# PEER sample-token replication: building h_rep with a VectorE block transpose and ScalarE copies instead of TensorE matmuls through PSUM

A Trainium2 kernel in raw Bass, reviewed for correctness before it was run.

## The reference

~~~python
import jax, jax.numpy as jnp
from jax import lax
import numpy as np
D_MODEL = 1024
BATCH = 1
SEQ = 256
DEPTH = 2
DEC_BATCH = 8
DEC_SEQ = 4
PAST_LEN = 2048
PAGE_SIZE = 128
GLA_HEADS = 4
GLA_DK = D_MODEL // 2
GLA_DV = D_MODEL
GLA_HDK = GLA_DK // GLA_HEADS
GLA_HDV = GLA_DV // GLA_HEADS
GLA_GATE_RANK = 16
GLA_TAU = 16.0
GLA_CHUNK = 64
GLA_SPLITS = [GLA_DK, 2 * GLA_DK, 2 * GLA_DK + GLA_DV, 2 * GLA_DK + 2 * GLA_DV]
GLA_IN = 2 * GLA_DK + 2 * GLA_DV + GLA_GATE_RANK
D_RNN = 1280
RG_BLOCKS = 8
RG_BLOCK = D_RNN // RG_BLOCKS
CONV_W = 4
RG_C = 8.0
PEER_HEADS = 8
PEER_NKEYS = 128
PEER_N = PEER_NKEYS * PEER_NKEYS
PEER_DQ = 256
PEER_DHALF = PEER_DQ // 2
PEER_TOPK = 16
PEER_TOKEN_BLOCK = 256
EPS = 1e-6
N_GLA = (DEPTH + 1) // 2
N_RG = DEPTH // 2
kernel_name = 'hybrid_gla_rglru_peer_step'
def rms_norm(x, gain):
    xf = x.astype(jnp.float32)
    y = xf * lax.rsqrt(jnp.mean(xf * xf, axis=-1, keepdims=True) + EPS)
    return (y * gain.astype(jnp.float32)).astype(x.dtype)
def gla_mixer(h, s0, w_in, w_gate2, b_gate, onorm_g, w_out):
    B, L, _ = h.shape
    f32 = jnp.float32
    q, k, v, g, lr = jnp.split(h @ w_in, GLA_SPLITS, axis=-1)
    log_a = jax.nn.log_sigmoid((lr @ w_gate2 + b_gate).astype(f32)) / GLA_TAU
    def heads(t, d):
        return t.astype(f32).reshape(B, L, GLA_HEADS, d).transpose(0, 2, 1, 3)
    q = heads(q, GLA_HDK) * (GLA_HDK ** -0.5)
    k = heads(k, GLA_HDK)
    v = heads(v, GLA_HDV)
    log_a = heads(log_a, GLA_HDK)
    C = min(GLA_CHUNK, L)
    n = -(-L // C)
    pad = n * C - L
    def to_chunks(t):
        t = jnp.pad(t, ((0, 0), (0, 0), (0, pad), (0, 0)))
        return t.reshape(B, GLA_HEADS, n, C, t.shape[-1]).transpose(2, 0, 1, 3, 4)
    causal = jnp.tril(jnp.ones((C, C), dtype=bool))
    def chunk_step(S, blk):
        qi, ki, vi, ai = blk
        b = jnp.cumsum(ai, axis=2)
        qd = qi * jnp.exp(b)
        kd = ki * jnp.exp(-b)
        scores = jnp.where(causal, jnp.einsum('bhtd,bhsd->bhts', qd, kd), 0.0)
        o = jnp.einsum('bhts,bhsv->bhtv', scores, vi) + jnp.einsum('bhtd,bhdv->bhtv', qd, S)
        b_end = b[:, :, -1, :]
        k_end = ki * jnp.exp(b_end[:, :, None, :] - b)
        S = S * jnp.exp(b_end)[..., None] + jnp.einsum('bhsd,bhsv->bhdv', k_end, vi)
        return S, o
    S, o = lax.scan(chunk_step, s0.astype(f32), (to_chunks(q), to_chunks(k), to_chunks(v), to_chunks(log_a)))
    o = o.transpose(1, 2, 0, 3, 4).reshape(B, GLA_HEADS, n * C, GLA_HDV)[:, :, :L]
    o = rms_norm(o, onorm_g)
    o = o.transpose(0, 2, 1, 3).reshape(B, L, GLA_DV) * jax.nn.silu(g.astype(f32))
    return o.astype(h.dtype) @ w_out, S.astype(s0.dtype)
def rglru_mixer(h, start, h0, conv0, w_in, conv_w, conv_b, w_a, b_a, w_x, b_x, lam, w_out):
    B, L, _ = h.shape
    f32 = jnp.float32
    y_br, x_br = jnp.split(h @ w_in, [D_RNN], axis=-1)
    xc = jnp.concatenate([conv0.astype(x_br.dtype), x_br], axis=1)
    xconv = conv_b + sum(xc[:, j:j + L] * conv_w[j] for j in range(CONV_W))
    new_conv = xc[:, L:]
    xf = xconv.astype(f32)
    xb = xf.reshape(B, L, RG_BLOCKS, RG_BLOCK)
    gate_r = jax.nn.sigmoid(jnp.einsum('blni,nio->blno', xb, w_a.astype(f32)).reshape(B, L, D_RNN) + b_a)
    gate_i = jax.nn.sigmoid(jnp.einsum('blni,nio->blno', xb, w_x.astype(f32)).reshape(B, L, D_RNN) + b_x)
    log_a = -RG_C * gate_r * jax.nn.softplus(-lam.astype(f32))
    reset = ((start + jnp.arange(L)) == 0)[None, :, None]
    a = jnp.where(reset, 0.0, jnp.exp(log_a))
    mult = jnp.where(reset, 1.0, jnp.sqrt(-jnp.expm1(2.0 * log_a)))
    bx = mult * gate_i * xf
    def combine(left, right):
        return (left[0] * right[0], right[0] * left[1] + right[1])
    a_cum, b_cum = lax.associative_scan(combine, (a, bx), axis=1)
    hs = a_cum * h0.astype(f32)[:, None, :] + b_cum
    out = (hs * jax.nn.gelu(y_br.astype(f32))).astype(h.dtype) @ w_out
    return out, hs[:, -1].astype(h0.dtype), new_conv.astype(conv0.dtype)
def peer_mixer(h, w_q, sub_keys, u_tab, v_tab):
    B, L, D = h.shape
    T = B * L
    nb = -(-T // PEER_TOKEN_BLOCK)
    xt = jnp.pad(h.reshape(T, D), ((0, nb * PEER_TOKEN_BLOCK - T), (0, 0))).reshape(nb, PEER_TOKEN_BLOCK, D)
    f32 = jnp.float32
    def block(xb):
        tb = xb.shape[0]
        q = (xb @ w_q).astype(f32).reshape(tb, PEER_HEADS, 2, PEER_DHALF)
        s = jnp.einsum('thpd,hpnd->thpn', q, sub_keys.astype(f32))
        s_top, i_top = lax.top_k(s, PEER_TOPK)
        cand = (s_top[:, :, 0, :, None] + s_top[:, :, 1, None, :]).reshape(tb, PEER_HEADS, PEER_TOPK * PEER_TOPK)
        cidx = (i_top[:, :, 0, :, None] * PEER_NKEYS + i_top[:, :, 1, None, :]).reshape(tb, PEER_HEADS, PEER_TOPK * PEER_TOPK)
        best, pos = lax.top_k(cand, PEER_TOPK)
        idx = jnp.take_along_axis(cidx, pos, axis=-1)
        g = jax.nn.softmax(best, axis=-1)
        act = jax.nn.gelu(jnp.einsum('thkd,td->thk', u_tab[idx], xb).astype(f32))
        wgt = (g * act).astype(xb.dtype)
        return jnp.einsum('thk,thkd->td', wgt, v_tab[idx])
    out = lax.map(block, xt).reshape(nb * PEER_TOKEN_BLOCK, D)[:T]
    return out.reshape(B, L, D)
def trunk(x, c, start, gla_s0, rg_h0, rg_conv0, p):
    B = x.shape[0]
    gla_new, rg_h_new, rg_conv_new = [], [], []
    cond = jax.nn.silu(c)
    for i in range(DEPTH):
        mod = (cond @ p['ada_w'][i] + p['ada_b'][i]).astype(x.dtype).reshape(B, 6, D_MODEL)
        sh1, sc1, g1, sh2, sc2, g2 = [mod[:, j, None, :] for j in range(6)]
        hm = rms_norm(x, p['norm_mix_g'][i]) * (1 + sc1) + sh1
        j = i // 2
        if i % 2 == 0:
            mixed, s_new = gla_mixer(hm, gla_s0[j], p['gla_w_in'][j], p['gla_w_gate2'][j], p['gla_b_gate'][j],
                                     p['gla_onorm_g'][j], p['gla_w_out'][j])
            gla_new.append(s_new)
        else:
            mixed, h_new, conv_new = rglru_mixer(hm, start, rg_h0[j], rg_conv0[j], p['rg_w_in'][j], p['rg_conv_w'][j],
                                                 p['rg_conv_b'][j], p['rg_w_a'][j], p['rg_b_a'][j], p['rg_w_x'][j],
                                                 p['rg_b_x'][j], p['rg_lambda'][j], p['rg_w_out'][j])
            rg_h_new.append(h_new)
            rg_conv_new.append(conv_new)
        x = x + g1 * mixed
        hm = rms_norm(x, p['norm_ffn_g'][i]) * (1 + sc2) + sh2
        x = x + g2 * peer_mixer(hm, p['peer_w_q'][i], p['peer_sub_keys'][i], p['peer_u'][i], p['peer_v'][i])
    y = rms_norm(x, p['final_norm_g'])
    return y, jnp.stack(gla_new), jnp.stack(rg_h_new), jnp.stack(rg_conv_new)
def setup_inputs(seed: int = 0) -> dict:
    key = jax.random.key(seed)
    ks = iter(jax.random.split(key, 40))
    f32 = jnp.float32
    def nrm(shape, scale):
        return jax.random.normal(next(ks), shape, f32) * scale
    def gain(shape):
        return 1.0 + nrm(shape, 0.01)
    lam_u = jax.random.uniform(next(ks), (N_RG, D_RNN), f32, 0.9, 0.999)
    lam_p = lam_u ** (1.0 / RG_C)
    rg_lambda = jnp.log(lam_p) - jnp.log1p(-lam_p)
    return {
        'x_prompt': nrm((BATCH, SEQ, D_MODEL), 1.0),
        'x_sample': nrm((DEC_BATCH, DEC_SEQ, D_MODEL), 1.0),
        'c_prompt': nrm((BATCH, D_MODEL), 1.0),
        'c_sample': nrm((DEC_BATCH, D_MODEL), 1.0),
        'state_gla': nrm((N_GLA, DEC_BATCH, GLA_HEADS, GLA_HDK, GLA_HDV), 1.0),
        'state_rglru_h': nrm((N_RG, DEC_BATCH, D_RNN), 0.5),
        'state_rglru_conv': nrm((N_RG, DEC_BATCH, CONV_W - 1, D_RNN), 1.0),
        'ada_w': nrm((DEPTH, D_MODEL, 6 * D_MODEL), 0.5 * D_MODEL ** -0.5),
        'ada_b': nrm((DEPTH, 6 * D_MODEL), 0.01),
        'norm_mix_g': gain((DEPTH, D_MODEL)),
        'norm_ffn_g': gain((DEPTH, D_MODEL)),
        'gla_w_in': nrm((N_GLA, D_MODEL, GLA_IN), D_MODEL ** -0.5),
        'gla_w_gate2': nrm((N_GLA, GLA_GATE_RANK, GLA_DK), GLA_GATE_RANK ** -0.5),
        'gla_b_gate': nrm((N_GLA, GLA_DK), 0.01),
        'gla_onorm_g': gain((N_GLA, GLA_HDV)),
        'gla_w_out': nrm((N_GLA, GLA_DV, D_MODEL), GLA_DV ** -0.5),
        'rg_w_in': nrm((N_RG, D_MODEL, 2 * D_RNN), D_MODEL ** -0.5),
        'rg_conv_w': nrm((N_RG, CONV_W, D_RNN), CONV_W ** -0.5),
        'rg_conv_b': nrm((N_RG, D_RNN), 0.01),
        'rg_w_a': nrm((N_RG, RG_BLOCKS, RG_BLOCK, RG_BLOCK), RG_BLOCK ** -0.5),
        'rg_b_a': nrm((N_RG, D_RNN), 0.01),
        'rg_w_x': nrm((N_RG, RG_BLOCKS, RG_BLOCK, RG_BLOCK), RG_BLOCK ** -0.5),
        'rg_b_x': nrm((N_RG, D_RNN), 0.01),
        'rg_lambda': rg_lambda,
        'rg_w_out': nrm((N_RG, D_RNN, D_MODEL), D_RNN ** -0.5),
        'peer_w_q': nrm((DEPTH, D_MODEL, PEER_HEADS * PEER_DQ), D_MODEL ** -0.5),
        'peer_sub_keys': nrm((DEPTH, PEER_HEADS, 2, PEER_NKEYS, PEER_DHALF), PEER_DHALF ** -0.5),
        'peer_u': nrm((DEPTH, PEER_N, D_MODEL), D_MODEL ** -0.5),
        'peer_v': nrm((DEPTH, PEER_N, D_MODEL), 0.5),
        'final_norm_g': gain((D_MODEL,)),
    }
def reference(x_prompt, x_sample, c_prompt, c_sample, state_gla, state_rglru_h, state_rglru_conv,
              ada_w, ada_b, norm_mix_g, norm_ffn_g, gla_w_in, gla_w_gate2, gla_b_gate, gla_onorm_g, gla_w_out,
              rg_w_in, rg_conv_w, rg_conv_b, rg_w_a, rg_b_a, rg_w_x, rg_b_x, rg_lambda, rg_w_out,
              peer_w_q, peer_sub_keys, peer_u, peer_v, final_norm_g):
    p = dict(ada_w=ada_w, ada_b=ada_b, norm_mix_g=norm_mix_g, norm_ffn_g=norm_ffn_g,
             gla_w_in=gla_w_in, gla_w_gate2=gla_w_gate2, gla_b_gate=gla_b_gate, gla_onorm_g=gla_onorm_g,
             gla_w_out=gla_w_out, rg_w_in=rg_w_in, rg_conv_w=rg_conv_w, rg_conv_b=rg_conv_b, rg_w_a=rg_w_a,
             rg_b_a=rg_b_a, rg_w_x=rg_w_x, rg_b_x=rg_b_x, rg_lambda=rg_lambda, rg_w_out=rg_w_out,
             peer_w_q=peer_w_q, peer_sub_keys=peer_sub_keys, peer_u=peer_u, peer_v=peer_v,
             final_norm_g=final_norm_g)
    dt = x_prompt.dtype
    gla0 = jnp.zeros((N_GLA, BATCH, GLA_HEADS, GLA_HDK, GLA_HDV), state_gla.dtype)
    h0 = jnp.zeros((N_RG, BATCH, D_RNN), state_rglru_h.dtype)
    conv0 = jnp.zeros((N_RG, BATCH, CONV_W - 1, D_RNN), state_rglru_conv.dtype)
    y_prompt, gla_p, h_p, conv_p = trunk(x_prompt, c_prompt.astype(dt), 0, gla0, h0, conv0, p)
    y_sample, gla_s, h_s, conv_s = trunk(x_sample, c_sample.astype(x_sample.dtype), PAST_LEN,
                                         state_gla, state_rglru_h, state_rglru_conv, p)
    return (y_prompt, y_sample, gla_p, gla_s, h_p, h_s, conv_p, conv_s)
_drawn_inputs = setup_inputs
def setup_inputs(seed=0):
    import zlib
    import numpy as np
    out = dict(_drawn_inputs(seed))
    spreads = {}
    factors = {'norm_mix_g': 4.28,
     'norm_ffn_g': 36.24,
     'gla_b_gate': 8.0,
     'gla_onorm_g': 33.163,
     'rg_b_a': 42.868,
     'rg_b_x': 31.961,
     'final_norm_g': 32.801,
     'rg_conv_b': 4.758}
    for name, (base, spread) in spreads.items():
        noise = np.random.default_rng([zlib.crc32(name.encode()), seed]).standard_normal(out[name].shape)
        drawn = base * np.exp(spread * noise) if base else spread * noise
        out[name] = __import__('jax').numpy.asarray(drawn.astype(out[name].dtype))
    for name, factor in factors.items():
        out[name] = (out[name] * factor).astype(out[name].dtype)
    return out
~~~

## The kernel before

This version passed the check below.

Parts that the change does not touch are left out, as marked.

~~~python
from contextlib import ExitStack
import concourse.bass as bass
from concourse import mybir
F32 = mybir.dt.float32
F32R = mybir.dt.float32r
U32 = mybir.dt.uint32
F16 = mybir.dt.float16
ALU = mybir.AluOpType
ACT = mybir.ActivationFunctionType
AX_X = mybir.AxisListType.X
P = 128
D = 1024
KD = D // P
SEQ = 256
NB, NT = 8, 4
T = SEQ + NB * NT
NSEQ = 1 + NB
EPS = 1e-6
HEADS, HDV = 4, 256
CH = 64
NCH = SEQ // CH
TAU = 16.0
RANK = 16
DR = 1280
RT = DR // P
PH, TOPK, NKEY = 8, 16, 128
SLOTS = PH * TOPK
TOKS = 4
LATE = SEQ // TOKS
EARLY = NKEY - LATE
POOL_LOWS = 52
POOL_ALL = POOL_LOWS + LATE
PICKS = PH // 4 * TOPK
EXP_AT = (15, 35, 47)
W_SCALE = 32768.0
GRING = 3
GUSES = [len(range(b, 2 * PICKS, GRING)) for b in range(GRING)]
def spread(first, step):
    at = {}
    for n in range(PICKS):
        at.setdefault(first + n * step // 4, []).append(n)
    return at
DOT_AT, DOT_SUM_AT = spread(3, 7), spread(4, 7)
MIX_SCALE_AT, MIX_ADD_AT = spread(62, 7), spread(63, 7)
SGELU_AT, SPROD_AT = 59, 60
LOWEST = -3.0e38
RING = 4
FOLDS = {1: tuple((0, kk) for kk in range(1, KD - 2)), 2: ((0, 1), (2, 3), (4, 5))}
FOLDS[3], FOLDS[4] = FOLDS[1], FOLDS[2]
FOLD_BEFORE = {n: sum(len(FOLDS[m]) for m in range(1, n)) for n in FOLDS}
STATES_FIRST, STATES_AFTER = 3, 3
PAR_COLS = {}
_at = 0
for _name, _n in (("ada_b", 96), ("mix_g", 16), ("ffn_g", 16), ("final_g", 8), ("b_gate", 4), ("onorm_g", 2),
                  ("lam", RT), ("b_a", RT), ("b_x", RT), ("conv_w", 4 * RT), ("conv_b", RT)):
    PAR_COLS[_name] = (_at, _at + _n)
    _at += _n
PAR_N = _at
CON_COLS = {}
_at = 0
for _name, _n in (("ident", 128), ("iota", 128), ("keep", T), ("causal", CH), ("sample_causal", 32), ("seq_mask", NB)):
    CON_COLS[_name] = (_at, _at + _n)
    _at += _n
CON_N = _at
GATE_PAIRS = [[(0, 0), (1, 0), (0, 1), (1, 1), (2, 1), (1, 2), (2, 2), (3, 2)],
              [(2, 3), (3, 3), (4, 3), (3, 4), (4, 4)]]
SEGMENTS = [("ada_a", 16, "raw"), ("gla_in", 24, "split"), ("gla_out", 8, "split"),
            ("wq0", 16, "split"), ("uv0", 256, "split"), ("rg_in", 20, "split"),
            ("rg_out", 8, "split"), ("wq1", 16, "split"), ("uv1", 256, "split")]
ADA_ORDER = (1, 0, 2, 3, 4, 6, 7, 5, 8, 9, 10, 11)
GAP_SLOTS = {5: (11520, 12544, 13568, 14592, 16640, 17664, 19200, 6912),
# ... lines 72 to 74 left out
UV_ADA, UV_ADA_AT = 7, 8
MIX_ADA = {j: [] for j in range(24)}
for _a in range(24):
    MIX_ADA[_a // 4 * 3 + max(0, _a % 4 - 1)].append(16 + _a)
MIX_ITEMS = []
for _c in range(24):
    MIX_ITEMS += [("w", _c)] + [("ada", _a) for _a in MIX_ADA[_c]]
MIX_AT = {item: at for at, item in enumerate(MIX_ITEMS)}
RG_PLAN = [("w", _c) for _c in range(13)] + [("g", 0)] + [("w", _c) for _c in range(13, 17)] + [("g", 1)]
RG_PLAN += [("w", _c) for _c in range(17, 20)]
RG_ITEMS = ([("w", _c) for _c in range(15)] + [("g", _c) for _c in range(4)] + [("w", _c) for _c in range(15, 19)]
            + [("g", _c) for _c in range(4, 8)] + [("w", 19)])
RG_AT = {item: at for at, item in enumerate(RG_ITEMS)}
ADA_BANK = (0, 1, 2, 3, 2)
FIRST_SQUARES = {3: (0, 1, 2), 5: (3, 4, 5), 7: (6, 7)}
MIX_ROW = {7: (2, 0), 9: (2, 1), 13: (3, 0), 15: (3, 1), 18: (4, 0), 19: (4, 1)}
MIX_MODS = {10: 2, 16: 3, 20: 4}
STREAM, SPLIT, LOWS, BANKED, RAW = {}, {}, {}, {}, {}
# ... lines 93 to 108 left out
def build_step(nc, xt, ct, par, con, ada, gla_in, w_lr, w_gate2, gla_out, wq, keys, u_tab, u_rows, v_tab, rg_in, gates,
               rg_out, rg_tail, gla_state, h_state, conv_state,
               y_out, gla_p_out, gla_s_out, h_out, conv_p_out, conv_s_out):
    with ExitStack() as ctx:
        def sb(name, shape, dt=F32):
            return ctx.enter_context(nc.sbuf_tensor(name, shape, dt))
        def sem(name):
            return ctx.enter_context(nc.semaphore(name))
# ... lines 117 to 124 left out
        oh_eq = sb("oh_eq", [P, TOKS, NKEY], F16)
        sel_w = sb("sel_w", [P, SEQ])
        mod = sb("mod", [P, 2, 6, KD, NSEQ])
        parm = sb("parm", [P, PAR_N])
# ... lines 129 to 134 left out
        x_keep = nc.dram_tensor("x_keep", [P, KD, T], F32).ap()
# ... lines 136 to 147 left out
        acts = area(0, NKEY, SEQ)
        h_rep, mix_acc = area(32768, D), area(32768, D)
        picked = [area(33792 + D * b, D) for b in range(GRING)]
        v_rows = v_tab.rearrange("l i j d -> (l i j) d")
# ... lines 152 to 198 left out
        HALF = RT // 2
        HG_POOL = 5
# ... lines 201 to 234 left out
        pu = ctx.enter_context(nc.psum_tensor("pu", [P, 4, 512], F32))
        pm = ctx.enter_context(nc.psum_tensor("pm", [P, 4, 512], F32))
# ... lines 237 to 242 left out
        GAP_BANK = {5: 2, 6: 3, 7: 3, 8: 3, 9: 2, 10: 3, 11: 2}
# ... lines 244 to 321 left out
        LOW_BEFORE = {"gla_in": 0, "gla_out": KD, "wq0": 2 * KD, "rg_in": 3 * KD, "rg_out": 4 * KD, "wq1": 5 * KD}
        HIGH_BEFORE = {"gla_in": 0, "gla_out": KD + 1, "wq0": 2 * KD + 2, "rg_in": 3 * KD + 3, "rg_out": 4 * KD + 4,
                       "wq1": 5 * KD + 4}
        TR = [("v0", 0, 2), ("v0", 1, 3), ("v0", 2, 0), ("v0", 3, 1), ("ke", 0, 2), ("kes", 0, 3), ("ke", 1, 0), ("ke", 2, 1),
              ("ke", 3, 3), ("v1", 0, 2), ("vs", 0, 3), ("v1", 1, 2), ("v1", 2, 3), ("v1", 3, 2)]
        TR_KE_LAST, TR_VS = 8, 10
        TR_AFTER = {4: 1, 5: 2, 6: 3, 7: 4, 8: 6, 9: 5, 10: 9, 11: 10, 12: 11, 13: 13}
        O_BANK = [3, 2, 3, 2]
        OG_ORDER = [0, 2, 1, 3, 4, 5, 6, 7]
        OG_AT = [OG_ORDER.index(kk) for kk in range(KD)]
        NORM_OF = {0: "gla_in", 1: "wq0", 2: "rg_in", 3: "wq1"}
# ... lines 333 to 336 left out
        GATE_OUTS = [3, 5]
# ... lines 338 to 368 left out
        def _(sp_):
# ... lines 370 to 486 left out
            for two in range(KD // 2):
                sp_.wait_ge(out_ready, 2 * two + 2)
                sp_.dma_start(y_out[:, 2 * two:2 * two + 2, :], hid[:, 2 * two:2 * two + 2, :]).then_inc(y_done, 16)
            sp_.wait_ge(y_done, 16 * KD // 2)
        @block.gpsimd
        def _(pool):
            def fold_squares(n):
                for at, (a, b) in enumerate(FOLDS[n]):
                    pool.wait_ge(sq_ready, n * KD + b + 1)
                    if at and FOLDS[n][at - 1][0] == a:
                        pool.wait_ge(sq_added, FOLD_BEFORE[n] + at)
                    pool.tensor_tensor(hid[:, a, :], hid[:, a, :], hid[:, b, :], ALU.add).then_inc(sq_added, 1)
            def norm_samples(n, lay, j_shift):
                h_s = hid[:, :, SEQ:T].rearrange("p k (b t) -> p k b t", b=NB)
# ... lines 501 to 515 left out
                pool.tensor_tensor(hid_lo[:, :, SEQ:T], hid[:, :, SEQ:T], hid_hi[:, :, SEQ:T].bitcast(F32),
                                   ALU.subtract).then_inc(smp_low, 1)
            def peer_pool(lay):
                m0, g0 = SPLIT[f"uv{lay}"], lay * LATE
                pool.wait_ge(hl_ready, LOW_BEFORE[f"wq{lay}"] + KD)
                pool.wait_ge(smp_low, 2 + 2 * lay)
                pool.wait_ge(x_out, 16 * (lay + 1))
                if lay == 0:
# ... lines 524 to 643 left out
        def _(act):
# ... lines 645 to 658 left out
            def ada_half(g, half, acc):
                if half == 0:
                    act.wait_ge(raw_used, KD * (g + 1))
                if g or half:
                    act.wait_ge(ada_tr, 2 * g + half)
                act.activation(ada_row[:], acc[:, half * P:half * P + P], ACT.Copy).then_inc(ada_row_ready, 1)
            def ada_bias(g, turned):
                act.wait_ge(ada_tr, 2 * g + 2)
# ... lines 667 to 679 left out
            def high(s4, s2, full):
                act.wait_ge(raw_full[s4], full)
                act.activation(w_hi[:, s2, :], raw[:, s4, :], ACT.Copy).then_inc(hi_done, 1)
            def project(name, dest, after, gaps):
                total, m0, n0 = counts[name], SPLIT[name], STREAM[name]
                gap_half(gaps[0], 0)
                def group(i, first, halves=0):
                    for s in range(2 if first else 0, 4):
                        act.wait_ge(split_used, i * 4 + (m0 + s - 1))
                        if not (first and s < 2):
                            act.activation(dest[:, i * 4 + (s - 2), :], pu[:, (s - 2) % 4, 0:T], ACT.Copy).then_inc(pu_evac, 1)
                        high(s, s % 2, i * 16 + (n0 // RING + 1) * 16)
                        if halves and s + halves < 2 * len(gaps):
                            gap_half(gaps[(s + halves) // 2], (s + halves) % 2)
                group(0, True, -1)
                if total > 4:
                    group(1, False, 3)
                    with act.Fori(2, total // 4) as i:
                        group(i, False)
                for s in range(2):
                    act.wait_ge(split_used, m0 + total - 1 + s)
                    act.activation(dest[:, total - 2 + s, :], pu[:, 2 + s, 0:T], ACT.Copy).then_inc(pu_evac, 1)
                    slot, full = u_load(after, s)
                    high(slot, s, full)
# ... lines 704 to 720 left out
            def square(n, kk):
                if n:
                    act.wait_ge(x_ready, (n - 1) * KD + kk + 1)
                act.activation(hid[:, kk, :], x[:, kk, :], ACT.Square).then_inc(sq_ready, 1)
            def norm_high(n, lay, j_shift):
                for kk in range(KD):
                    if kk == (1 if n else 2):
                        act.wait_ge(smp_ready, n + 1)
                        act.activation(hid_hi[:, :, SEQ:T], hid[:, :, SEQ:T], ACT.Copy).then_inc(hh_ready, 1)
                    act.wait_ge(hid_ready, n * KD + kk + 1)
                    act.activation(hid_hi[:, kk, 0:SEQ], hid[:, kk, 0:SEQ], ACT.Identity,
                                   bias=mod[:, lay, j_shift, kk, 0:1]).then_inc(hh_ready, 1)
            def out_ahead(name):
# ... lines 734 to 748 left out
                    square(n, kk)
            def peer(lay):
                project(f"wq{lay}", qp, lay, (11,) if lay else (5, 6))
                if lay == 0:
                    act.wait_ge(gla_p_done, 16)
                    act.wait_ge(st_out, 16 * NB)
                else:
                    act.wait_ge(outs_done, 16 * 3)
                for n in range(9):
                    act.wait_ge(s_ready, lay * 9 + n + 1)
                    act.activation(scor[n // 4][:, 4 * (n % 4):4 * (n % 4) + 4, :],
                                   pm[:, n % 4, :].rearrange("p (a n) -> p a n", a=4), ACT.Copy).then_inc(s_evac, 1)
                act.wait_ge(hrep_ready, lay + 1)
                for half in range(2):
                    last = act.activation(h_rep[:, half * 512:half * 512 + 512], pm[:, 1 + half, :], ACT.Copy)
                last.then_inc(hrep_done, 1)
                name = f"uv{lay}"
                m0, g0 = SPLIT[name], lay * LATE
                full0 = (STREAM[name] // RING + 1) * 16
                def gelu(tile, s):
                    act.activation(acts[:, bass.ds(tile, 1), :], pu[:, s % 4, 0:SEQ].unsqueeze(1),
                                   ACT.Gelu_apprx_tanh).then_inc(pu_evac, 1)
                def gelu_in_place(s):
                    act.activation(pu[:, s % 4, 0:SEQ], pu[:, s % 4, 0:SEQ], ACT.Gelu_apprx_tanh).then_inc(u_gelu, 1)
                def softmax_exp(tt):
                    act.wait_ge(shift_ready, lay * 3 + tt + 1)
                    shifted = slot[:, 2, :] if tt < 2 else slot_s[:, 2, :]
                    act.activation(shifted, shifted, ACT.Exp).then_inc(exp_ready, 1)
# ... lines 777 to 784 left out
                def times_high(i, c):
# ... lines 786 to 788 left out
                    for t in range(TOKS):
                        last = act.activation(oh_w[:, 0, t, :], oh_eq[:, t, :], ACT.Copy,
                                              scale=sel_w[:, bass.ds(i * 16 + (c * TOKS + t), 1)])
                    last.then_inc(oh_hi_ready, 1)
                def late_start():
# ... lines 794 to 806 left out
                def weight_high(tile, s):
                    act.activation(hid_lo[:, s % 4, 0:SEQ].unsqueeze(1), acts[:, bass.ds(tile, 1), :], ACT.Copy).then_inc(wh_ready, 1)
                def v_step(c):
                    act.wait_ge(split_used, m0 + NKEY + c - 1)
# ... lines 811 to 825 left out
                def sample_step(c):
                    for n in DOT_SUM_AT.get(c, ()):
                        act.wait_ge(dot_ready, lay * PICKS + n + 1)
                        act.activation(picked[n % GRING], picked[n % GRING], ACT.Copy,
                                       accum_out=pick_u[:, n:n + 1]).then_inc(dot_done, 1)
                    if c == SGELU_AT:
                        act.wait_ge(dot_done, (lay + 1) * PICKS)
                        act.activation(pick_g, pick_u, ACT.Gelu_apprx_tanh).then_inc(sgelu_ready, 1)
                    for n in MIX_SCALE_AT.get(c, ()):
                        act.wait_ge(swa_ready, lay + 1)
                        picked_wait(PICKS + n)
                        src = picked[(PICKS + n) % GRING]
                        act.activation(src if n else mix_acc, src, ACT.Identity,
                                       scale=pick_wa[:, n:n + 1]).then_inc(scaled_ready, 1)
                for c in range(EARLY):
                    u_early(c)
                    if c in EXP_AT:
                        softmax_exp(EXP_AT.index(c))
                late_start()
                with act.Fori(0, LATE // 4 - 1) as i:
                    for c in range(4):
                        u_late(i, c)
                for c in range(2):
                    u_late(LATE // 4 - 1, c)
                times_high(0, LATE - 1)
                for c in range(NKEY):
                    v_step(c)
                    sample_step(c)
                    if lay == 0 and c == 119:
# ... lines 855 to 857 left out
                    if c == NKEY - 2:
                        root_table(sel_w[:, 0:1])
                for half in range(2):
                    act.wait_ge(v_bank, lay * 3 + 2 * half + 1)
                    act.activation(v_tok_out[:, 2 * half, :], pm[:, 2 * half, :], ACT.Copy).then_inc(v_evac_act, 1)
            act.wait_ge(x_in, 16)
            for kk in range(KD):
# ... lines 865 to 876 left out
            def evac(n):
# ... lines 878 to 880 left out
                dst = {"v0": lambda: v_tok[:, c, 0:512], "v1": lambda: v_tok[:, c, 512:1024], "ke": lambda: ke_tok[:, c, :],
                       "vs": lambda: v_s, "kes": lambda: ke_s}[kind]()
                act.activation(dst, pm[0:rows, bank, 0:width], ACT.Copy).then_inc(tr_evac, 1)
            def o_copy(c):
                act.wait_ge(o_ready, c + 1)
                act.activation(o_sq[c], pm[:, O_BANK[c], :], ACT.Square)
                act.activation(o_tok[c], pm[:, O_BANK[c], :], ACT.Copy).then_inc(o_evac, 1)
            def gate_step(j):
                if j == 5:
                    act.wait_ge(lr_ready, 1)
                    act.activation(lr_t, pm[0:RANK, 0, 0:T], ACT.Copy).then_inc(lrt_ready, 1)
                if j == 6:
                    act.wait_ge(z_ready, 1)
# ... lines 894 to 909 left out
            def out_tile(t):
                act.wait_ge(split_used, SPLIT["gla_in"] + t + 1)
                act.activation(proj[:, t, :], pu[:, t % 2, 0:T], ACT.Copy if t < 16 else ACT.Silu).then_inc(pu_evac, 1)
            for j in range(24):
                if j >= 2:
# ... lines 915 to 925 left out
                if j == 20:
# ... lines 927 to 929 left out
                    act.activation(o_sq[NCH], pu[:, 3, 0:HDV], ACT.Square)
                    act.activation(o_s, pu[:, 3, 0:HDV], ACT.Copy).then_inc(os_evac, 1)
                if j == 21:
                    o_copy(2)
# ... lines 934 to 949 left out
            for kk in range(KD):
                if kk == 3:
                    act.wait_ge(og_ready, KD + 2)
                    act.activation(hid_hi[:, :, SEQ:T], gt[:, :, SEQ:T], ACT.Copy).then_inc(hh_ready, 1)
                act.wait_ge(og_ready, OG_AT[kk] + 1)
                act.activation(hid_hi[:, kk, 0:SEQ], gt[:, kk, 0:SEQ], ACT.Copy).then_inc(hh_ready, 1)
            high(1, 1, (STREAM["gla_out"] // RING + 1) * 16)
            project_out("gla_out", 1)
# ... lines 958 to 969 left out
            def rg_evac(c):
                act.wait_ge(split_used, m_rg + c + 1)
                act.activation(rows[:, c, :], pu[:, c % 4, 0:T], ACT.Copy if c < 17 else ACT.Gelu_apprx_tanh).then_inc(pu_evac, 1)
            def rg_step(c):
                rg_evac(c - 2)
# ... lines 975 to 1014 left out
            for kk in range(KD):
# ... lines 1016 to 1019 left out
                else:
                    act.wait_ge(hg_ready, kk - HG_POOL + 1)
                act.activation(hid_hi[:, kk, :], yb[:, kk, :], ACT.Copy).then_inc(hh_ready, 1)
            gap_half(10, 0)
            project_out("rg_out", 3)
# ... lines 1025 to 1032 left out
        def _(pe):
            mm = pe.matmul
            def three(out, cols, kk, r_hi, r_lo, s, n_k, stop=True):
                s2 = s % 2
                mm(out, w_hi[:, s2, cols], r_hi, start=(kk == 0), stop=False)
# ... lines 1038 to 1043 left out
            def square_sum(n, kk):
# ... lines 1045 to 1050 left out
                else:
                    pe.wait_ge(sq_ready, n * KD + kk + 1)
                last = mm(pm[:, 0, 0:T], ones, hid[:, kk, :], start=(kk == 0), stop=(kk == KD - 1))
                if kk == KD - 1:
                    last.then_inc(sum_ready, 1)
            def ada_chunk(a, slot, full, acc):
                kk = a % KD
                pe.wait_ge(raw_full[slot], full)
                for part in range(4):
                    last = mm(acc[32 * part:32 * part + NSEQ, 0:256], cond[:, kk, :], raw[:, slot, part * 256:part * 256 + 256],
                              start=(kk == 0), stop=(kk == KD - 1), skip_group_check=True)
                last.then_inc(raw_used, 1)
            def gap_sums(g):
                pe.wait_ge(gap_in[g], 16 * KD)
                for kk in range(KD):
                    for part in range(4):
                        last = mm(gap_acc(g)[32 * part:32 * part + NSEQ, :], cond[:, kk, :],
                                  gap_slot(g, kk)[:, part * 256:part * 256 + 256],
                                  start=(kk == 0), stop=(kk == KD - 1), skip_group_check=True)
                    last.then_inc(raw_used, 1)
            def ada_turn(g, half, turned):
                pe.wait_ge(ada_row_ready, 2 * g + half + 1)
                pe.transpose(turned[:, half * P:half * P + P], ada_row[:], ident).then_inc(ada_tr, 1)
            def first_sums(g):
                for kk in range(KD):
# ... lines 1076 to 1078 left out
                    for part in range(4):
                        last = mm(acc[32 * part:32 * part + NSEQ, 0:256], cond[:, kk, :], first_w[:, at, part * 256:part * 256 + 256],
                                  start=(kk == 0), stop=(kk == KD - 1), skip_group_check=True)
                    last.then_inc(raw_used, 1)
                    if g == 0:
                        for tile in FIRST_SQUARES.get(kk, ()):
                            square_sum(0, tile)
                    if g and kk in (1, 3):
                        turn(g - 1, kk // 2)
            def turn(g, half):
                ada_turn(g, half, pu[:, ADA_BANK[g], 2 * P:4 * P])
            def uv_ada():
                pe.wait_ge(mod_ready, UV_ADA)
                pe.wait_ge(s_evac, 9)
                pe.wait_ge(hrep_done, 1)
                gap_sums(UV_ADA)
            def project(name, norm=None, gaps=()):
                l0, u0 = LOWS[name], BANKED[name]
                if norm is None:
                    pe.wait_ge(hh_ready, HIGH_BEFORE[name] + 1)
                    pe.wait_ge(hl_ready, LOW_BEFORE[name] + 1)
                else:
                    pe.wait_ge(smp_low, norm + 1)
                def group(i, first):
                    for s in range(4):
                        pe.wait_ge(lo_done, i * 4 + (l0 + s + 1))
                        if not first or u0 + s >= 4:
# ... lines 1106 to 1111 left out
                        if first and s < 2 * len(gaps):
                            ada_turn(gaps[s // 2], s % 2, gap_turned(gaps[s // 2]))
                group(0, True)
                with pe.Fori(1, counts[name] // 4) as i:
                    group(i, False)
            def peer(lay):
# ... lines 1118 to 1121 left out
                for n in range(9):
                    if n < 4:
                        pe.wait_ge(pu_evac, BANKED[f"wq{lay}"] + 4 * n + 4)
                    if n >= 4:
                        pe.wait_ge(s_evac, lay * 9 + n - 3)
                    if n < 8:
                        for a in range(4):
                            hp = 4 * (n % 4) + a
                            last = mm(pm[:, n % 4, a * P:a * P + P], qp[:, hp, (n // 4) * P:(n // 4) * P + P], key[:, hp, :],
                                      start=True, stop=True)
                    else:
                        for hp in range(16):
                            at = hp // 4 * 32
                            last = mm(pm[at:at + 32, 0, (hp % 4) * P:(hp % 4) * P + P], qp[:, hp, SEQ:T], key[:, hp, :],
                                      start=True, stop=True)
                    last.then_inc(s_ready, 1)
                pe.wait_ge(s_evac, lay * 9 + 7)
                for kk in range(KD):
                    for g in range(4):
                        last = mm(pm[g * 32:g * 32 + 32, 1 + kk // 4, kk % 4 * P:kk % 4 * P + P], hid[:, kk, SEQ:T], ident,
                                  start=True, stop=True)
                last.then_inc(hrep_ready, 1)
                name = f"uv{lay}"
                m0, n0, u0, l0, g0 = SPLIT[name], lay * NKEY, BANKED[name], LOWS[name], lay * LATE
                def turn_slots(tt):
                    pe.wait_ge(slot_ready, lay * 2 + tt + 1)
                    if tt == 0:
                        pe.wait_ge(s_evac, lay * 9 + 9)
                    pe.wait_ge(hrep_done, lay + 1)
                    for a in range(3):
                        pe.transpose(words[a][:, tt * P:tt * P + P], part_d[a], ident)
                    pe.transpose(first_p[tt], part_f[:, 0, :], ident).then_inc(slot_t, 1)
                def u_high(s):
                    for kk in range(KD):
                        mm(pu[:, s, 0:SEQ], w_hi[:, s % 2, kk * P:kk * P + P], hid_hi[:, kk, 0:SEQ], start=(kk == 0), stop=False)
                        mm(pu[:, s, 0:SEQ], w_hi[:, s % 2, kk * P:kk * P + P], hid_lo[:, kk, 0:SEQ], start=False, stop=False)
                def u_low(s, s2):
                    for kk in range(KD):
                        last = mm(pu[:, s, 0:SEQ], w_lo[:, s2, kk * P:kk * P + P], hid_hi[:, kk, 0:SEQ], start=False,
                                  stop=(kk == KD - 1))
                    last.then_inc(split_used, 1)
                def u_early(i, s, by_pool=True):
                    pe.wait_ge(hi_done, i * 4 + (m0 + s + 1))
                    pe.wait_ge(pu_evac, i * 4 + (u0 + s - 3))
# ... lines 1166 to 1212 left out
                for s in range(4):
                    u_late(0, s, True)
                with pe.Fori(1, LATE // 4) as i:
                    for s in range(4):
                        u_late(i, s, False)
                def v_four(i, first=False, final=False):
                    for s in range(4):
# ... lines 1220 to 1230 left out
                        last.then_inc(split_used, 1)
                v_four(0, first=True)
                with pe.Fori(1, NKEY // 4 - 1) as i:
                    v_four(i)
                pe.wait_ge(mix_added, (lay + 1) * (PICKS - 1))
                pe.wait_ge(u_prod, (lay + 1) * LATE)
                for kk in range(KD):
                    last = mm(pu[:, 3, kk * 32:kk * 32 + 32], mix_acc[:, kk * P:kk * P + P], sum4, start=True, stop=True)
                last.then_inc(s_mix, 1)
                v_four(NKEY // 4 - 1, final=True)
                pe.wait_ge(xs_ready, lay + 1)
                for half in range(2):
                    pe.wait_ge(v_evac_act, 2 * lay + half + 1)
                    pe.wait_ge(v_evac_vec, 2 * lay + half + 1)
                    for a in range(4):
                        if half:
                            pe.wait_ge(x_ready, (2 * lay + 1) * KD + a + 1)
                        for tb in range(2):
                            last = pe.transpose(v_turned(half * 4 + a)[:, tb * P:tb * P + P],
                                                v_tok_out[:, half * 2 + tb, a * P:a * P + P], ident)
                        last.then_inc(v_turn, 1)
            pe.wait_ge(ones_set, 1)
# ... lines 1253 to 1400 left out
            for j in range(24):
# ... lines 1402 to 1405 left out
                if j == 0:
                    pe.wait_ge(smp_low, 1)
                if j in MIX_ROW:
                    turn(*MIX_ROW[j])
# ... lines 1410 to 1447 left out
            for g in (8, 9):
                gap_sums(g)
            pe.wait_ge(smp_low, 3)
            def rg_chunk(c):
                pe.wait_ge(lo_done, LOWS["rg_in"] + c + 1)
# ... lines 1453 to 1513 left out
        def _(dve):
# ... lines 1515 to 1552 left out
            def norm_apply(n, lay, j_shift):
# ... lines 1554 to 1556 left out
                def low_part(kk):
                    dve.wait_ge(hh_ready, HIGH_BEFORE[name] + kk + (1 if kk < (1 if n else 2) else 2))
                    stt(hid_lo[:, kk, 0:SEQ], hid[:, kk, 0:SEQ], shift(kk), hid_hi[:, kk, 0:SEQ].bitcast(F32),
                        ALU.add, ALU.subtract).then_inc(hl_ready, 1)
                for kk in range(KD):
# ... lines 1562 to 1646 left out
                    link(tt_(sp[:, 5, :], sp[:, 5, :], sp[:, 3, :], ALU.mult))
                if part == 4:
                    link(ts(sp[:, 6, :], pcol("lam"), -4.0, 0.0, ALU.mult, ALU.max))
                    link(stt(sp[:, 7, :], sp[:, 5, :], 8.0, sp[:, 6, :], ALU.mult, ALU.add))
                    ts(sp[:, 8, :], sp[:, 7, :], -2.0, None, ALU.mult).then_inc(sp_ready, 1)
            def route(lay, tt):
                heads_n = PH if tt < 2 else 2
                slots_n = heads_n * TOPK
                dve.wait_ge(s_evac, lay * 9 + (4, 8, 9)[tt])
                top16(scor[tt], 2 * heads_n, NKEY, val, idx)
                pair = val.rearrange("p (h two) a -> p h two a", two=2)
                if tt == 0:
                    dve.wait_ge(hrep_done, lay + 1)
                dve.tensor_copy(idx_f[:, 0:2 * heads_n], idx[:, 0:2 * heads_n])
                link(dve.tensor_copy(second_val[:, 0:heads_n], pair[:, 0:heads_n, 1, :]))
                link(tt_(cand[:, 0:heads_n, :].rearrange("p h (a b) -> p h a b", a=TOPK),
                         bc(pair[:, 0:heads_n, 0, :], P, heads_n, TOPK, TOPK),
                         second_val[:, 0:heads_n].unsqueeze(2).to_broadcast([P, heads_n, TOPK, TOPK]), ALU.add))
                top16(cand, heads_n, 256, best, pos)
                if tt == 1:
                    dve.wait_ge(slot_t, lay * 2 + tt)
                    dve.tensor_copy(sel_w[:, 0:P], first_p[0])
                sl = slot if tt < 2 else slot_s
                by_head = sl[:, 2, :].rearrange("p (h a) -> p h a", h=heads_n)
                tt_(by_head, best[:, 0:heads_n], best[:, 0:heads_n, 0:1].to_broadcast([P, heads_n, TOPK]),
                    ALU.subtract).then_inc(shift_ready, 1)
                flat = pos[:, 0:heads_n].rearrange("p h a -> p (h a)")
                ts(pa[:, 0:slots_n], flat, 4, None, ALU.logical_shift_right)
                link(ts(pb[:, 0:slots_n], flat, 15, None, ALU.bitwise_and))
                dve.tensor_copy(pa_f[:, 0:slots_n], pa[:, 0:slots_n])
                link(dve.tensor_copy(pb_f[:, 0:slots_n], pb[:, 0:slots_n]))
                place = iota[:, 0:TOPK].unsqueeze(1).to_broadcast([P, slots_n, TOPK])
                pair_i = idx_f.rearrange("p (h two) a -> p h two a", two=2)
                for which, src in enumerate((pa_f, pb_f)):
# ... lines 1681 to 1693 left out
                if tt < 2:
                    link(dve.tensor_copy(twice[2][:, :, 0], slot[:, 2, :]))
                    dve.tensor_copy(part_f[:, 0, :], twice[2][:, :, 0])
                    link(tt_(part_f[:, 1, :], slot[:, 2, :], twice[2][:, :, 0], ALU.subtract))
                    dve.tensor_copy(twice[2], bc(part_f[:, 1, :], P, SLOTS, 2)).then_inc(slot_ready, 1)
            def peer(lay):
                if lay:
                    dve.wait_ge(mod_ready, 11)
                norm_coef(1 + 2 * lay, pcol("ffn_g", lay * KD, lay * KD + KD), lay, 3)
                norm_inverse(1 + 2 * lay)
                norm_apply(1 + 2 * lay, lay, 3)
                lows(f"wq{lay}", 2, (11,) if lay else (5, 6))
                for tt in range(3):
                    route(lay, tt)
                name = f"uv{lay}"
                m0, n0, u0, g0, l0 = SPLIT[name], lay * NKEY, BANKED[name], lay * LATE, lay * LATE
                link(ts(pa_f[:, 0:PICKS], slot_s[:, 0, :], float(NKEY), float(lay * NKEY * NKEY), ALU.mult, ALU.add))
                link(tt_(pa_f[:, 0:PICKS], pa_f[:, 0:PICKS], slot_s[:, 1, :], ALU.add))
                dve.tensor_copy(pick_id, pa_f[:, 0:PICKS])
                dve.tensor_copy(pick_w, slot_s[:, 2, :]).then_inc(ids_ready, 1)
                dve.wait_ge(slot_t, lay * 2 + 2)
                dve.tensor_copy(sel_w[:, P:2 * P], first_p[1]).then_inc(sel_ready, 1)
                numbers = iota_b[:].rearrange("p (x d) -> p x d", d=2).unsqueeze(1).to_broadcast([P, TOKS, NKEY // 2, 2])
                def of_tokens(i, c, which):
                    return doubled[which][:, bass.ds(i * 16 + c * TOKS, TOKS), :].unsqueeze(2).to_broadcast(
# ... lines 1719 to 1757 left out
                    dve.wait_ge(wh_ready, n + 1)
                    tt_(hid_lo[:, 4 + s % 4, 0:SEQ].unsqueeze(1), acts[:, bass.ds(tile, 1), :],
                        hid_lo[:, s % 4, 0:SEQ].bitcast(F32).unsqueeze(1), ALU.subtract).then_inc(w_ready, 1)
                def v_step(c):
                    if c:
                        low(m0 + NKEY + c, c % 4, c % 2)
                    if c < NKEY - 1:
                        weight_low(c + 1, n0 + c + 1, c + 1)
                def sample_step(c):
                    for n in DOT_AT.get(c, ()):
                        row = picked[n % GRING]
                        if n == 0:
                            dve.wait_ge(hrep_done, lay + 1)
                        dve.wait_ge(picked_in[n % GRING], 16 * (lay * GUSES[n % GRING] + n // GRING + 1))
                        tt_(row, row, h_rep, ALU.mult).then_inc(dot_ready, 1)
                    if c == SPROD_AT:
                        link(dve.tensor_reduce(sum4, ident.rearrange("p (g t) -> p t g", g=4), AX_X, ALU.add))
                        dve.wait_ge(sgelu_ready, lay + 1)
                        tt_(pick_wa, pick_g, pick_w, ALU.mult).then_inc(swa_ready, 1)
                    for n in MIX_ADD_AT.get(c, ()):
                        if n:
                            dve.wait_ge(scaled_ready, lay * PICKS + n + 1)
                            if n > 1:
                                dve.wait_ge(mix_added, lay * (PICKS - 1) + n - 1)
                            tt_(mix_acc, mix_acc, picked[(PICKS + n) % GRING], ALU.add).then_inc(mix_added, 1)
# ... lines 1783 to 1853 left out
            def gla_step(j):
                if j == 2:
                    for kk in range(KD):
                        ts(hid[:, kk, 0:SEQ], hid[:, kk, 0:SEQ], mod[:, 0, 0, kk, 0:1], None, ALU.add).then_inc(hid_full, 1)
                if j == 3:
                    dve.memset(sc_s, 0.0)
# ... lines 1860 to 2038 left out
            for kk in range(KD):
                stt(hid[:, kk, :], x[:, kk, :], pcol("final_g", kk, kk + 1), root, ALU.mult, ALU.mult).then_inc(out_ready, 1)
_PARAMS = ["xt", "ct", "par", "con", "ada", "gla_in", "w_lr", "w_gate2", "gla_out", "wq", "keys", "u_tab", "u_rows", "v_tab",
           "rg_in", "gates", "rg_out", "rg_tail", "gla_state", "h_state", "conv_state"]
_OUTS = [("y", (P, KD, T)), ("gla_p", (P, HEADS, HDV)), ("gla_s", (NB, P, D)), ("h", (P, RT, NSEQ)),
         ("conv_p", (P, RT, 3)), ("conv_s", (P, RT, NB, 3))]
def kernel(**inputs):
# ... lines 2046 to 2064 left out
    for name, v in (("ident", np.eye(P)), ("iota", np.tile(np.arange(P), (P, 1))), ("keep", np.tile(keep, (P, 1))),
                    ("causal", np.triu(np.ones((CH, CH)))),
                    ("sample_causal", np.tile(np.triu(np.ones((32, 32))) * (seq_of[:, None] == seq_of[None]), (2, 1))),
                    ("seq_mask", np.tile(seq_of[:, None] == np.arange(NB)[None], (2, 1)))):
# ... lines 2069 to 2104 left out
    for name in _PARAMS:
        a = np.ascontiguousarray(arrays[name])
        feed[f"in_{name}"] = a
        args.append(nc.dram_tensor(f"in_{name}", a.shape, mybir.dt.from_np(a.dtype), kind="ExternalInput").ap())
    for name, shape in _OUTS:
        args.append(nc.dram_tensor(f"out_{name}", shape, F32, kind="ExternalOutput").ap())
# ... lines 2111 to 2121 left out
~~~

## The change

The sample rows of the normed activations have to appear token-major, repeated on all four 32-partition groups, for the PEER dot products. TensorE used to do this with identity matmuls into two PSUM banks, which ScalarE then evacuated. Now VectorE transposes `hid[:, :, SEQ:T]` in 32×32 blocks into `sel_w`, which is idle at that point. ScalarE spreads the blocks into `h_rep` with sixteen small copies, hidden between the early U steps, which takes work and waits off TensorE's path into the U phase.

~~~diff
--- before.py
+++ after.py
@@ -44,8 +44,9 @@
 MIX_SCALE_AT, MIX_ADD_AT = spread(62, 7), spread(63, 7)
 SGELU_AT, SPROD_AT = 59, 60
 LOWEST = -3.0e38
 RING = 4
+REP_AT = 2
 FOLDS = {1: tuple((0, kk) for kk in range(1, KD - 2)), 2: ((0, 1), (2, 3), (4, 5))}
 FOLDS[3], FOLDS[4] = FOLDS[1], FOLDS[2]
 FOLD_BEFORE = {n: sum(len(FOLDS[m]) for m in range(1, n)) for n in FOLDS}
 STATES_FIRST, STATES_AFTER = 3, 3
@@ -757,12 +758,12 @@
                 for n in range(9):
                     act.wait_ge(s_ready, lay * 9 + n + 1)
                     act.activation(scor[n // 4][:, 4 * (n % 4):4 * (n % 4) + 4, :],
                                    pm[:, n % 4, :].rearrange("p (a n) -> p a n", a=4), ACT.Copy).then_inc(s_evac, 1)
-                act.wait_ge(hrep_ready, lay + 1)
-                for half in range(2):
-                    last = act.activation(h_rep[:, half * 512:half * 512 + 512], pm[:, 1 + half, :], ACT.Copy)
-                last.then_inc(hrep_done, 1)
+                def replicate(g, a):
+                    act.activation(h_rep[32 * g:32 * g + 32, :].rearrange("p (k a j) -> p k a j", k=KD, a=4)[:, :, a, :],
+                                   sel_w[32 * a:32 * a + 32, :].rearrange("p (k j) -> p k j", k=KD),
+                                   ACT.Copy).then_inc(hrep_done, 1)
                 name = f"uv{lay}"
                 m0, g0 = SPLIT[name], lay * LATE
                 full0 = (STREAM[name] // RING + 1) * 16
                 def gelu(tile, s):
@@ -838,8 +839,13 @@
                         act.activation(src if n else mix_acc, src, ACT.Identity,
                                        scale=pick_wa[:, n:n + 1]).then_inc(scaled_ready, 1)
                 for c in range(EARLY):
                     u_early(c)
+                    if c == REP_AT:
+                        act.wait_ge(hrep_ready, lay + 1)
+                    if REP_AT <= c < REP_AT + 8:
+                        for a in range(2):
+                            replicate((c - REP_AT) // 2, (c - REP_AT) % 2 * 2 + a)
                     if c in EXP_AT:
                         softmax_exp(EXP_AT.index(c))
                 late_start()
                 with act.Fori(0, LATE // 4 - 1) as i:
@@ -1089,9 +1095,8 @@
                 ada_turn(g, half, pu[:, ADA_BANK[g], 2 * P:4 * P])
             def uv_ada():
                 pe.wait_ge(mod_ready, UV_ADA)
                 pe.wait_ge(s_evac, 9)
-                pe.wait_ge(hrep_done, 1)
                 gap_sums(UV_ADA)
             def project(name, norm=None, gaps=()):
                 l0, u0 = LOWS[name], BANKED[name]
                 if norm is None:
@@ -1134,21 +1139,14 @@
                             at = hp // 4 * 32
                             last = mm(pm[at:at + 32, 0, (hp % 4) * P:(hp % 4) * P + P], qp[:, hp, SEQ:T], key[:, hp, :],
                                       start=True, stop=True)
                     last.then_inc(s_ready, 1)
-                pe.wait_ge(s_evac, lay * 9 + 7)
-                for kk in range(KD):
-                    for g in range(4):
-                        last = mm(pm[g * 32:g * 32 + 32, 1 + kk // 4, kk % 4 * P:kk % 4 * P + P], hid[:, kk, SEQ:T], ident,
-                                  start=True, stop=True)
-                last.then_inc(hrep_ready, 1)
                 name = f"uv{lay}"
                 m0, n0, u0, l0, g0 = SPLIT[name], lay * NKEY, BANKED[name], LOWS[name], lay * LATE
                 def turn_slots(tt):
                     pe.wait_ge(slot_ready, lay * 2 + tt + 1)
                     if tt == 0:
                         pe.wait_ge(s_evac, lay * 9 + 9)
-                    pe.wait_ge(hrep_done, lay + 1)
                     for a in range(3):
                         pe.transpose(words[a][:, tt * P:tt * P + P], part_d[a], ident)
                     pe.transpose(first_p[tt], part_f[:, 0, :], ident).then_inc(slot_t, 1)
                 def u_high(s):
@@ -1655,17 +1653,18 @@
                 dve.wait_ge(s_evac, lay * 9 + (4, 8, 9)[tt])
                 top16(scor[tt], 2 * heads_n, NKEY, val, idx)
                 pair = val.rearrange("p (h two) a -> p h two a", two=2)
                 if tt == 0:
-                    dve.wait_ge(hrep_done, lay + 1)
+                    dve.wait_ge(s_evac, lay * 9 + 9)
                 dve.tensor_copy(idx_f[:, 0:2 * heads_n], idx[:, 0:2 * heads_n])
                 link(dve.tensor_copy(second_val[:, 0:heads_n], pair[:, 0:heads_n, 1, :]))
                 link(tt_(cand[:, 0:heads_n, :].rearrange("p h (a b) -> p h a b", a=TOPK),
                          bc(pair[:, 0:heads_n, 0, :], P, heads_n, TOPK, TOPK),
                          second_val[:, 0:heads_n].unsqueeze(2).to_broadcast([P, heads_n, TOPK, TOPK]), ALU.add))
                 top16(cand, heads_n, 256, best, pos)
                 if tt == 1:
                     dve.wait_ge(slot_t, lay * 2 + tt)
+                    dve.wait_ge(hrep_done, 16 * (lay + 1))
                     dve.tensor_copy(sel_w[:, 0:P], first_p[0])
                 sl = slot if tt < 2 else slot_s
                 by_head = sl[:, 2, :].rearrange("p (h a) -> p h a", h=heads_n)
                 tt_(by_head, best[:, 0:heads_n], best[:, 0:heads_n, 0:1].to_broadcast([P, heads_n, TOPK]),
@@ -1702,8 +1701,10 @@
                 norm_coef(1 + 2 * lay, pcol("ffn_g", lay * KD, lay * KD + KD), lay, 3)
                 norm_inverse(1 + 2 * lay)
                 norm_apply(1 + 2 * lay, lay, 3)
                 lows(f"wq{lay}", 2, (11,) if lay else (5, 6))
+                dve.wait_ge(smp_low, 2 + 2 * lay)
+                dve.transpose(sel_w[:].rearrange("p (k j) -> p k j", k=KD), hid[:, :, SEQ:T]).then_inc(hrep_ready, 1)
                 for tt in range(3):
                     route(lay, tt)
                 name = f"uv{lay}"
                 m0, n0, u0, g0, l0 = SPLIT[name], lay * NKEY, BANKED[name], lay * LATE, lay * LATE
@@ -1766,9 +1767,9 @@
                 def sample_step(c):
                     for n in DOT_AT.get(c, ()):
                         row = picked[n % GRING]
                         if n == 0:
-                            dve.wait_ge(hrep_done, lay + 1)
+                            dve.wait_ge(hrep_done, 16 * (lay + 1))
                         dve.wait_ge(picked_in[n % GRING], 16 * (lay * GUSES[n % GRING] + n // GRING + 1))
                         tt_(row, row, h_rep, ALU.mult).then_inc(dot_ready, 1)
                     if c == SPROD_AT:
                         link(dve.tensor_reduce(sum4, ident.rearrange("p (g t) -> p t g", g=4), AX_X, ALU.add))
~~~

## The check

The check is the build for the chip, then a run in the instruction-level simulator with its race detector on. The run must end, and the outputs must be finite and agree with the reference within bounds. The ways it can end:

A. it passes
B. a data race: two accesses to the same memory (SBUF, PSUM or DRAM) that nothing orders, a PSUM bank conflict among them
C. a semaphore race: a wait that different increments can meet, or an increment or clear that is not ordered with a wait and can change what the wait sees
D. deadlock or hang: instructions wait on each other for ever, whether the build finds the cycle, the simulator stops, or the run times out
E. NaN or inf turns up in an output or on the way
F. wrong values: finite, but they differ from the reference by more than the check allows
G. a read of memory that was never written or still holds another tile's data, or an access out of bounds
H. the build refuses the kernel: no space, an operand or instruction that the hardware rules do not allow, or a check of the builder such as low-precision accumulation
I. the chip stops the program with an error

## The review, before the run

**Layout.** A VectorE transpose works on independent 32×32 blocks, as the Trainium skill's VectorE page says. For block (a, k) this gives `sel_w[32a+i, 32k+j] = hid[32a+j, k, SEQ+i]`, which is token i, feature 128k+32a+j. `replicate(g, a)` writes `h_rep[32g+i, 128k+32a+j]` through `"p (k a j) -> p k a j"` with a fixed. That is the old result of the identity matmuls. `sel_w` is `[P, SEQ]`, and 8·32 = 256 columns, so it is filled exactly. The path is pure fp32 copying.

**Counts.** c runs from 2 to 9 with two copies each. `(c - REP_AT) // 2` gives g = 0..3 and `(c - REP_AT) % 2 * 2 + a` gives a = 0..3, so all sixteen pairs occur once. `hrep_done` therefore rises by 16 per layer, and the waits ask for `16 * (lay + 1)`. `hrep_ready` rises by 1 per layer, as its wait expects. Each has one incrementing engine in the visible code.

**Input of the transpose.** GpSimd finishes the sample columns before its `smp_low` increment. Norms 0..3 give 1..4, and `2 + 2 * lay` gives 2 and 4. A later overwrite is `square(n, kk)`, which waits for `x_ready`; VectorE raises that for this layer only after the transpose.

**`sel_w` reuse.**
- ScalarE reads it after `act.wait_ge(hrep_ready, lay + 1)`.
- VectorE overwrites columns 0..127 in `route(lay, 1)` after the full `hrep_done` wait, and columns 128..255 later still.
- In layer 1 the transpose could meet layer 0's `times_high` readers or `root_table(sel_w[:, 0:1])`. VectorE has by then waited on `hh_ready` increments that ScalarE issues after both.

**`h_rep` reuse.** ScalarE writes it later than before, still after the `gla_p_done`/`st_out` or `outs_done` waits. It shares its place with `mix_acc`, which is written only from c = 62 of the V steps; before that, at c = 59, ScalarE has waited on `dot_done`. The first dot waits for all sixteen copies.

**Waits removed on TensorE.** The old `hrep_done` waits covered banks 1 and 2 of `pm`, which no longer carry this data. `turn_slots(0)` keeps `s_evac` at 9 and `uv_ada` keeps `s_evac` 9, so the score banks are read out before reuse. In `route`, `hrep_done` became `s_evac, lay * 9 + 9`. That still implies that all score matmuls have finished with `qp` and `key`, in case the scratch overlaps them.

**Deadlock.**
- `route(1)` needs ScalarE to reach c = 9. Before that ScalarE needs the transpose, which comes before `route(0)`.
- ScalarE's first softmax wait is at c = 15, and its `shift_ready` comes from `route(0)`.
- The new `smp_low` wait comes after `lows`, whose progress already needs TensorE past its own `smp_low` wait.
- The `s_evac` 9 wait depends only on TensorE scores and ScalarE copies.

No cycle appears.

**Operand rules.** The copies move 32 partitions between start partitions 0, 32, 64 and 96, with one SBUF input. The VectorE rule about start quadrants concerns two inputs, so it does not apply. `Copy` needs no table switch.

**Least trusted place.** `dve.transpose` gets a three-dimensional fp32 access pattern with a row step of T = 288 on the source. If the builder accepts only a flat two-dimensional operand, or restricts the dtype, it would refuse the kernel. Both views have shape [128, 8, 32], the inner run is exactly 32, and both total dimensions divide by 32, so a streaming block transpose fits. The second residue is an unseen use of `hrep_done` still counting `lay + 1`, which one copy would satisfy too early. Every visible use was updated.

Chances: A 0.79, B 0.06, C 0.01, D 0.03, E 0.01, F 0.03, G 0.01, H 0.06, I 0.00.

Forecast: A

## The result

The version passed the check.

## An earlier try

An earlier version of this change failed with a data race:

~~~text
PsumBankConflict: PSUM bank conflict (core 0): DVE WRITE(pm) and the earlier Activation READ(pm) both use PSUM bank 6, partitions 0-31, and nothing orders them: the earlier instruction is Activation instruction #211 and engine DVE is only synchronized with Activation instructions through #208. Two engines may not access one 2048-byte PSUM bank within the same 32-partition quadrant at the same time, reads included and whether or not their bytes overlap (here partitions 0-127 on Activation and 0-127 on DVE): the bank is one single-ported RAM per partition and the hardware does not arbitrate. On trn2 the NEFF runs to completion and NRT reports TRAINIUM_NC_ERROR_TYPE_PSUM_COLLISION (NRT_EXEC_COMPLETED_WITH_ERR, code 1004), a colliding read can return corrupted data and a colliding Activation or DVE write is mostly dropped; measured for every pairing of a PE write, an Activation read or write and a DVE read or write in one block, clean across quadrants and across banks. Order the two with a semaphore wait, or put them on different banks. (neuron-cc's scheduler fences such pairs, in a pass concourse does not run; Tile serializes the accesses to each PSUM bank.)
[cut]
~~~

From that version to this one:

~~~diff
--- before.py
+++ after.py
@@ -1647,18 +1647,20 @@
                     link(ts(sp[:, 6, :], pcol("lam"), -4.0, 0.0, ALU.mult, ALU.max))
                     link(stt(sp[:, 7, :], sp[:, 5, :], 8.0, sp[:, 6, :], ALU.mult, ALU.add))
                     ts(sp[:, 8, :], sp[:, 7, :], -2.0, None, ALU.mult).then_inc(sp_ready, 1)
             def route(lay, tt):
                 heads_n = PH if tt < 2 else 2
                 slots_n = heads_n * TOPK
                 dve.wait_ge(s_evac, lay * 9 + (4, 8, 9)[tt])
                 top16(scor[tt], 2 * heads_n, NKEY, val, idx)
                 pair = val.rearrange("p (h two) a -> p h two a", two=2)
+                if tt == 0:
+                    dve.wait_ge(s_evac, lay * 9 + 9)
                 dve.tensor_copy(idx_f[:, 0:2 * heads_n], idx[:, 0:2 * heads_n])
                 link(dve.tensor_copy(second_val[:, 0:heads_n], pair[:, 0:heads_n, 1, :]))
                 link(tt_(cand[:, 0:heads_n, :].rearrange("p h (a b) -> p h a b", a=TOPK),
                          bc(pair[:, 0:heads_n, 0, :], P, heads_n, TOPK, TOPK),
                          second_val[:, 0:heads_n].unsqueeze(2).to_broadcast([P, heads_n, TOPK, TOPK]), ALU.add))
                 top16(cand, heads_n, 256, best, pos)
                 if tt == 1:
                     dve.wait_ge(slot_t, lay * 2 + tt)
                     dve.wait_ge(hrep_done, 16 * (lay + 1))
~~~

## Which parts matter

Each of these was run through the same check:

- the change without its part at lines 761 to 842 (from `act.wait_ge(hrep_ready, lay + 1)`) of the kernel before: failed with a data race ("PsumBankConflict: PSUM bank conflict (core 0): DVE WRITE(pm) and the earlier Activation READ(pm) both use PSUM bank 6, partitions 0-31, and nothing orders them: the earlier instruction is Activation instruction #215 and engine DVE is only synchronized with Activation instructions through #213. Two engines may not access one 2048-byte PSUM bank within the same 32-partition quadrant at the same time, reads included and whether or not their bytes overlap (here partitions 0-127 on Activation and 0-127 on DVE): the bank is one single-ported RAM per partition ")
- the change without its part at lines 1093 to 1143 (from `pe.wait_ge(hrep_done, 1)`) of the kernel before: failed with a data race ("RaceCondition: Single-core race (core 0) / READ(sel_w) without proper synchronization with prior op WRITE(sel_w) which is DVE instruction #230, but this READ is only synchronized with DVE instructions through #229. / Prior Instruction I-11824 : DVE StreamTranspose wait:S[smp_low]>=2 out=[dt.float32@sel_w_set:[[256, 128], [1, 256]]] in=[dt.float32@arena_set+32512:[[36864, 128], [288, 8], [1, 32]]]  update:S[hrep_ready]++1")
- the change without its part at lines 1706 to 1770 (from `for tt in range(3):`) of the kernel before: deadlocked ("DeadlockException: Deadlock detected! / simulate(): machine quiescent with 31 timeline(s) still parked — deadlock: /   core 0 I-1168: parked on SemWait { wait: SyncWait { sync_type: semaphore, id: 126, ant_name: Some("hi_done"), wait_mode: sem_ge_imm, wait_value: Some(52), wait_reg: None }, receive_overhead_ns: 35 }")

## Why

The riskiest part is the set of orderings that `hrep_done` used to carry besides the data itself. The runs with a part left out, and the earlier try, decide most of it.

**VectorE scratch in `pm` against ScalarE's score reads.** In `route(lay, 0)` the first wait asks `s_evac` for only 4 of the layer's nine evacuations. The old `dve.wait_ge(hrep_done, lay + 1)` held VectorE until ScalarE had passed all nine and had also read `pm[:, 1 + half, :]`. With sixteen copies now far later, the change dropped that wait at this place.

The earlier try put nothing in its place. A VectorE write to `pm` met a ScalarE read in PSUM bank 6: the read was instruction #211, and VectorE was ordered only through #208. If #208 is the fourth score evacuation (n = 3), #211 is n = 6, which reads `pm[:, 2, :]`. The passing version adds `dve.wait_ge(s_evac, lay * 9 + 9)`, which covers every score read of the layer. Which scratch tensor lies in that bank is not shown; its first conflicting write must come after the added line.

**ScalarE must no longer read `pm` for `h_rep`.** With the ScalarE part left out, the same conflict returned with a read at #215 against #213. On the same counting, #213 is n = 8, and #214 and #215 are the two old half copies. The `s_evac` wait cannot order those, because they follow the ninth evacuation. The new wait on VectorE and the move of `h_rep`'s source to `sel_w` therefore belong together.

**One producer for `hrep_ready`.** With the TensorE part left out, its matmuls also raised `hrep_ready`. ScalarE's `act.wait_ge(hrep_ready, lay + 1)` could pass before the transpose, and the run reported a race on `sel_w`: ScalarE was ordered through VectorE #229 and the transpose was #230. In the passing version only the transpose is seen to raise it.

**A producer must exist.** With the VectorE hunks from the transpose on left out, the run deadlocked. In code order, ScalarE stops at `c == REP_AT`, in its early U loop, on `hrep_ready`. The increment that should release it, on the transpose before `for tt in range(3):`, is gone. `high` raises `hi_done` on ScalarE, so a parked `hi_done` wait agrees with a stalled ScalarE. The body of ScalarE's `u_early` is left out, so the exact step behind the value 52 is not settled.

**Order of the new waits.** VectorE's wait in `route(lay, 1)` for `16 * (lay + 1)` stands before that call's `shift_ready`. ScalarE makes its last copies at c = 9, while the softmax step that needs that second `shift_ready` is at c = 35. Copies placed after c = 35 would leave ScalarE waiting for `shift_ready` and VectorE for `hrep_done` (not run).

**Counts and layout.** Eight trips with two copies each cover g = 0..3 and a = 0..3 once, so `hrep_done` rises by 16 per layer. A wait of `lay + 1` would be met by one copy in layer 0 and by layer 0's copies in layer 1; in `sample_step` the fault would be masked, because VectorE has already waited for `16 * (lay + 1)` in `route(lay, 1)` (not run). Block transpose (a, k) puts feature 128k + 32a + j of token i at partition 32a + i, column 32k + j, and `replicate` writes it to column 128k + 32a + j of each group.

**Operand form.** The race text prints the instruction as built: a `StreamTranspose` with fp32 input `[[36864, 128], [288, 8], [1, 32]]`. The strided three-dimensional operand was accepted, and the full version's outputs agreed with the reference.

Not settled by any run: whether `dve.wait_ge(smp_low, 2 + 2 * lay)` and the `hrep_done` wait before `sel_w` is overwritten are each needed on their own.

## On a chip

The Trainium skill's page "VectorE: DVE Perf Modes" gives the VectorE transpose as 32×32 blocks and shows a bf16 timing; nothing shown covers an fp32 transpose with this strided operand on the chip, nor ScalarE copies whose input and output start at different 32-partition groups. The simulator pass rests on its model for both.

## The review in hindsight

The forecast was right. What decided it was going through every dropped `hrep_done` wait and counting the sixteen copies against `16 * (lay + 1)`. "Each has one incrementing engine in the visible code" was the right thing to check: with TensorE's old part kept, `hrep_ready` had two producers and `sel_w` raced.

There is a real flaw. The review accepts the replacement wait in `route` because "That still implies that all score matmuls have finished with `qp` and `key`, in case the scratch overlaps them." The earlier try shows another reason: VectorE scratch lies in `pm`, in a bank that ScalarE is still reading for the scores. The scratch definitions are left out above, so the exact overlap could not be read. But the bank question was asked only for TensorE, although the dropped VectorE wait had also ordered it behind ScalarE's reads of `pm`.

The place it trusted least, the three-dimensional fp32 transpose, was built and simulated without complaint.

## What to carry to other kernels

When a semaphore's increment moves later or to another producer, list everything each old wait ordered, not just the data it was named for. Here one wait also kept VectorE's PSUM writes off banks that ScalarE was reading. The Trainium skill's page "PSUM — Partial Sum Buffer" says to guard PSUM by bank and quadrant for any two engines, reads included, so ask of every removed wait which engines still share a bank. When a producer moves to another engine, remove the old increment as well, or the consumer's wait can be met by the wrong one.
